# A change to a kernel

A Trainium2 kernel in raw Bass. Each change is traced through the code before it is run; then its result is given, and at the end why.

## The inputs

From the reference program:

~~~python
D_MODEL = 1024
BATCH = 1
SEQ = 256
DEPTH = 1
PLE_DIM = 256
D_POOL = 512
POOL_WINDOWS = (2, 4, 8, 16)
N_POOL_GROUPS = len(POOL_WINDOWS)
POOL_GROUP = D_POOL // N_POOL_GROUPS
D_ATTN = D_MODEL - D_POOL
N_HEADS = 8
HEAD_DIM = D_ATTN // N_HEADS
MOBA_BLOCK = 256
MOBA_TOPK = 3
Q_CHUNK = 32
NUM_BUCKETS = 32
MAX_DISTANCE = 128
D_FF = 2816
CONV_WIDTH = 3
EPS = 1e-6
D_IN = D_POOL + 3 * D_ATTN
DEPTH_2 = 2
N_MEM = 256
N_MIXERS = 3
HEAD_DIM_2 = 64
MIX_HEADS = 12
MIX_WIDTH = MIX_HEADS * HEAD_DIM_2
XA_HEADS = 4
XA_WIDTH = XA_HEADS * HEAD_DIM_2
OUT_IN = MIX_WIDTH + XA_WIDTH
ROPE_THETA = 500000.0
ROT_DIM = HEAD_DIM_2 // 4
LN_EPS = 1e-5
RMS_EPS = 1e-6
DEEPNORM_ALPHA = (2.0 * DEPTH_2) ** 0.25
DEEPNORM_BETA = (8.0 * DEPTH_2) ** -0.25
NSA_KV_HEADS = 4
NSA_GROUP = MIX_HEADS // NSA_KV_HEADS
NSA_KV_WIDTH = NSA_KV_HEADS * HEAD_DIM_2
CMP_LEN = 32
CMP_STRIDE = 16
CMP_HIDDEN = 128
SEL_BLOCK = 64
SEL_TOPK = 16
WINDOW = 512
NSA_QBLOCK = 32
MLA_Q_RANK = 256
def setup_inputs(seed=0):
    out = dict(first_inputs(seed))
    for name, value in second_inputs(seed + 1).items():
        if name != "x":
            out[name + "_2"] = value
    return out
def setup_inputs(seed=0):
    import zlib
    import numpy as np
    out = dict(_drawn_inputs(seed))
    spreads = {}
    factors = {'conv_b': 3.584,
     'nsa_cmp_pe_2': 6.227,
     'mla_q_norm_2': 8.0,
     'mla_kv_norm_2': 8.0,
     'moe_b_grp_2': 6.314,
     'moe_b_exp_2': 8.0}
    for name, (base, spread) in spreads.items():
        noise = np.random.default_rng([zlib.crc32(name.encode()), seed]).standard_normal(out[name].shape)
        drawn = base * np.exp(spread * noise) if base else spread * noise
        out[name] = __import__('jax').numpy.asarray(drawn.astype(out[name].dtype))
    for name, factor in factors.items():
        out[name] = (out[name] * factor).astype(out[name].dtype)
    return out
~~~

## The kernel

This version passes the check below. Parts that the changes do not touch are left out, as marked.

~~~python
from contextlib import ExitStack
import numpy as np
import concourse.bass as bass
from concourse import mybir
F32 = mybir.dt.float32
F32R = mybir.dt.float32r
I32 = mybir.dt.int32
ALU = mybir.AluOpType
ACT = mybir.ActivationFunctionType
AX = mybir.AxisListType
T, D = 256, 1024
KC = 8
BIG = 1.0e30
DFF = 2816
NJ = DFF // 128
# ... lines 16 to 21 left out
    parts, rest = [], 2.0 * np.pi
    for _ in range(4):
# ... lines 24 to 61 left out
C_ID, C_MASK, C_COK, C_INV, C_CNT, C_RANK, C_FLIP, C_UP, C_ONE, C_IOTA = 0, 128, 384, 414, 438, 502, 506, 634, 762, 890
C_TWO = C_IOTA + CAP
C_ALL = C_TWO + CAP
class Queue:
# ... lines 66 to 68 left out
    def wait(self, *toks):
        for tok in toks:
            if tok is None:
                continue
            if isinstance(tok, list):
                self.wait(*tok)
                continue
            sem, n = tok
            if self.seen.get(sem.name, 0) < n:
                self.seen[sem.name] = n
                self.ops.append(("wait", sem, n))
    def do(self, fn, *toks, inc=True):
        self.wait(*toks)
        if self.serial and self.count:
            self.wait((self.sem, self.count))
        if not inc:
            self.ops.append(("op", fn, None, 0))
            return None
        self.count += 1
        self.ops.append(("op", fn, self.sem, 1))
        return (self.sem, self.count)
    def dma(self, fn, sem, *toks):
        self.wait(*toks)
        self.ops.append(("op", fn, sem, 16))
    def emit(self, eng, ops=None):
        for op in self.ops if ops is None else ops:
# ... lines 95 to 105 left out
            else:
                ins = op[1](eng)
                if op[2] is not None:
                    ins.then_inc(op[2], op[3])
class Place:
    made = []
    def __init__(self, ap):
        self.ap, self.free = ap, []
        Place.made.append(self)
class Slot:
    def __init__(self, ap, sems):
        self.ap, self.halves = ap, [Place(ap[:, 0:2048]), Place(ap[:, 2048:4096])]
        for h, s in zip(self.halves, sems):
# ... lines 119 to 122 left out
    free = property(None, give)
class Ring:
    def __init__(self, places):
        self.places, self.at = places, 0
    def take(self):
        p = self.places[self.at % len(self.places)]
        self.at += 1
        return p
def build(nc, ins, out, const, onehot, scratch):
    ctx = ExitStack()
    Place.made.clear()
    with ctx:
        def sb(name, shape, dt=F32):
            return ctx.enter_context(nc.sbuf_tensor(name, shape, dt))
        def sem(name):
            return ctx.enter_context(nc.semaphore(name))
        PE, V, S, G, SP = (Queue(sem(n)) for n in ("s_pe", "s_dve", "s_act", "s_pool", "s_sp"))
        G.serial = V.serial = S.serial = True
        banks = [Place(ctx.enter_context(nc.psum_tensor(f"ps{i}", [128, 512], F32))) for i in range(8)]
        work = Ring(banks[0:4])
        acc = banks[4:8]
# ... lines 144 to 151 stand in the diff
            ahead.extend(got)
        def fork(count, tok, short, long):
            queues = (PE, V, S, G, SP)
# ... lines 155 to 161 stand in the diff
            ends = []
            for path in (short, long):
                for q, (c, seen, _) in zip(queues, start):
                    q.count, q.seen, q.ops = c, dict(seen), []
                for r, a in zip(rings, at):
                    r.at = a
                for p, f in zip(Place.made, free):
                    p.free = list(f)
                for h, n in zip([h for p in slots for h in p.halves], n0):
                    h.n = n
# ... lines 172 to 178 stand in the diff
                two = [e[0][k] for e in ends]
                q.count = max(c for c, _, _ in two) + 1
                if q is SP:
                    q.count -= 1
                else:
                    for c, _, ops in two:
# ... lines 185 to 188 left out
            for p in Place.made:
                p.free = list(join)
            return join
# ... lines 192 to 198 stand in the diff
                       h.free if halves else [o.free for o in sl.halves])
                h.n += 16
                toks.append((h.sem, h.n))
            sl.free = []
            return sl, toks
        def cols(w, kc, n0, n):
            return (lambda a: a[:, 0:kc * n].rearrange("p (c n) -> p c n", c=kc),
                    w[:, n0:n0 + n].rearrange("(c p) n -> p c n", p=128))
# ... lines 207 to 212 stand in the diff
        cst = sb("cst", [128, C_ALL])
        colv = sb("colv", [128, 112])
        gains = [Place(sb(f"gain{i}", [128, D])) for i in range(2)]
        for i, g in enumerate(gains):
            g.sem, g.n = sem(f"s_g{i}"), 0
        with ExitStack() as same:
# ... lines 219 to 224 stand in the diff
        Tb = Ring([Place(sb(f"PT{i}", [128, 512])) for i in range(3)])
        small = sb("small", [128, 1600])
        mkT = sb("mkT", [128, 2, 2, T])
        mv = sb("mv", [128, 2, 2, T])
        wge = sb("wge", [128, 2, KC, 20])
# ... lines 230 to 239 left out
        ar_at = [0]
        def ar(n):
            a = arena[:, ar_at[0]:ar_at[0] + n]
            ar_at[0] += n
            assert ar_at[0] <= 12360
            return a
        G_MIX, G_FFN, PSC, QN, KN, CW, CB = 0, 8, 16, 20, 22, 23, 89
        s_x, s_cst, s_mem, s_small = sem("s_x"), sem("s_cst"), sem("s_mem"), sem("s_small")
        s_early, s_bias, s_out = sem("s_early"), sem("s_bias"), sem("s_out")
# ... lines 249 to 254 stand in the diff
        rb = ar(384)
        pes = ar(128)
        btab = ar(8 * 256).rearrange("p (h s) -> p h s", h=8)
        posi = sm(3).bitcast(I32)
        SP.dma(lambda e: e.dma_start(x[:, :, :], ins["x"][0].rearrange("(t p) d -> p t d", p=128)), s_x)
        SP.dma(lambda e: e.dma_start(mem, ins["mem_2"][0].rearrange("(t p) d -> p t d", p=128)), s_mem)
        S.dma(lambda e: e.dma_start(cst[:, :], const), s_cst)
        early = 0
        at = 0
# ... lines 264 to 273 left out
        NROWS = at
# ... lines 275 to 287 left out
        T_cst, T_x, T_mem = (s_cst, 16), (s_x, 16), (s_mem, 16)
# ... lines 289 to 302 left out
        def gain(i, row):
            g = gains[i]
            SP.dma(lambda e, a=g.ap, r=row: e.dma_start(a[:, :], r.partition_broadcast(128)), g.sem, g.free)
# ... lines 306 to 318 left out
        def evac(dst, src, tok, scale=None, eng=None):
            if eng is None:
                flip[0] ^= 1
                eng = "S" if flip[0] else "V"
            if eng == "S":
                if scale is None:
                    return S.do(lambda e: e.copy(dst, src), tok)
                return S.do(lambda e: e.mul(dst, src, scale), tok)
# ... lines 327 to 332 stand in the diff
                bk = work.take()
                PE.wait(tok, bk.free, T_cst)
                for q in range(4):
# ... lines 336 to 342 stand in the diff
                        kc = 2 * c + q
                        k = V.do(lambda e, b=bk.ap, q=q, kc=kc: e.tensor_scalar(
                            dst[:, kc, :], b[:, q * 256:q * 256 + 256], gcol[:, kc:kc + 1], None, ALU.mult),
                            d, T_col, *dfree)
                bk.free = [k]
                toks.append(k)
            return toks
        def rms_turn(src, tok, gcol, dst, dfree=()):
            for t in range(2):
                a = S.do(lambda e, t=t: e.activation(z[:, t, :], src[:, t, :], ACT.Square,
                                                     accum_out=sq[:, t:t + 1]), tok)
            r = rsqrt(rstd[:, 0:2], sq[:, 0:2], 1e-6, 1.0 / D, a)
            for t in range(2):
                k = V.do(lambda e, t=t: e.tensor_scalar(z[:, t, :], src[:, t, :], rstd[:, t:t + 1], None, ALU.mult), r)
            return turn(z, dst, k, gcol, dfree)
        def lin_tok(lT, ltok, kcs, w, n0, n, use):
            sl, wt = stream(cols(w, kcs, n0, n))
            wv = wview(sl, kcs, n)
            for t in range(2):
                bk = work.take()
                PE.wait(ltok, bk.free, wt)
                for k in range(kcs):
                    d = PE.do(lambda e, b=bk.ap, k=k, t=t: e.matmul(
                        b[:, 0:n], lT[:, k, t * 128:t * 128 + 128], wv[:, k, :],
                        start=(k == 0), stop=(k == kcs - 1)), inc=(k == kcs - 1))
                bk.free = [use(t, bk.ap, d)]
            sl.free = [d]
            return d
        def lin_feat(lT, ltok, kcs, w, n0, n, use):
            sl, wt = stream(cols(w, kcs, n0, n))
            wv = wview(sl, kcs, n)
            for c in range(n // 256):
                bk = work.take()
                PE.wait(ltok, bk.free, wt)
                for q in range(2):
                    for k in range(kcs):
                        d = PE.do(lambda e, b=bk.ap, k=k, q=q, c=c: e.matmul(
                            b[:, q * 256:q * 256 + 256], wv[:, k, (2 * c + q) * 128:(2 * c + q) * 128 + 128],
                            lT[:, k, :], start=(k == 0), stop=(k == kcs - 1)), inc=(q == 1 and k == kcs - 1))
# ... lines 382 to 390 stand in the diff
            r = rsqrt(rstd[:, 2:4], sq[:, 4:6], 1e-6, 1.0 / D, a)
            res = []
            for t in range(2):
                k = V.do(lambda e, t=t: e.scalar_tensor_tensor(
                    z[:, t, :], z[:, t, :], rstd[:, 2 + t:3 + t], g.ap[:, :], ALU.mult, ALU.mult), r, gtok)
                k2 = G.do(lambda e, t=t: e.tensor_tensor(x[:, t, :], x[:, t, :], z[:, t, :], ALU.add), k)
# ... lines 397 to 415 left out
        def layer_norm(i, jn):
            gg, gt = gain(0, ins["ln_g_2"][i, jn])
            gb, bt = gain(1, ins["ln_b_2"][i, jn])
# ... lines 419 to 433 left out
        def attention(jobs, ready, pair_out):
            n = len(jobs)
            for i in range(n + 3):
# ... lines 437 to 478 left out
                if 2 <= i <= n + 1:
# ... lines 480 to 483 left out
                    for o, (q, s) in enumerate(todo):
                        d = PE.do(lambda e, o=o, q=q, s=s, b=bk.ap, P=j["P"].ap: e.transpose(
                            b[:, o * 128:o * 128 + 128], P[:, q * 256 + s * 128:q * 256 + s * 128 + 128], ident),
                            inc=(o == len(todo) - 1))
# ... lines 488 to 492 left out
                if i >= 3:
# ... lines 494 to 501 left out
                    for o, (l, r) in enumerate(mm):
                        d = PE.do(lambda e, o=o, l=l, r=r, b=ob.ap, hp=hp, t=t, n=len(mm): e.matmul(
                            b[hp:hp + 64, t * 128:t * 128 + 128], l, r, start=(o == 0), stop=(o == n - 1)),
                            inc=(o == len(mm) - 1))
# ... lines 506 to 518 left out
        bk = work.take()
        PE.wait(T_early, T_cst)
        d1 = PE.do(lambda e, b=bk.ap: e.transpose(b[:, 0:NROWS], rows[0:NROWS, :], ident[0:NROWS, 0:NROWS]))
        T_col = V.do(lambda e, b=bk.ap: e.tensor_copy(colv[:, 0:NROWS], b[:, 0:NROWS]), d1)
        bk.free = [T_col]
# ... lines 524 to 548 left out
        def rope(x1, x2, k, lo, hi, heads, tmp, tok, p=128):
# ... lines 550 to 561 left out
        a = G.do(lambda e: e.memset(relx[32:33, :], 1.0))
        bk = work.take()
        d = PE.do(lambda e, b=bk.ap: e.matmul(b[0:8, 0:384], relx[0:33, :], oh[0:33, :], start=True, stop=True),
                  T_early, a, bk.free)
        k = V.do(lambda e, b=bk.ap: e.tensor_copy(rb[0:8, :], b[0:8, 0:384]), d)
        bk.free = [k]
# ... lines 568 to 579 stand in the diff
            bk.free = [k]
            T_bias.append(k)
        peT = sm(64)
        bk = work.take()
        d = PE.do(lambda e, b=bk.ap: e.transpose(b[:, 0:64], pes[0:64, :], ident[0:64, 0:64]), bk.free)
        T_peT = V.do(lambda e, b=bk.ap: e.tensor_copy(peT, b[:, 0:64]), d)
# ... lines 586 to 592 stand in the diff
            w = ins["mem_w_kv_2"][i]
            def keep_k(c, b, tok, i=i):
                k = evac(mkT[:, i, :, :], b[:, :].rearrange("p (c t) -> p c t", c=2), tok)
                T_mk.append(k)
                return k
            def keep_v(t, b, tok, i=i):
                k = evac(mv[:, i, t, :], b[:, 0:256], tok)
                T_mk.append(k)
# ... lines 601 to 628 stand in the diff
            r, c = 64 * (h % 2), h // 2
            bt = btab[:, h, 128:256] if t == 0 else btab[:, h, :]
# ... lines 631 to 637 stand in the diff
        attention(pair_jobs(8, moba), toks["q"] + toks["k"] + toks["v"], moba_out)
        for g in range(4):
            src, tok = uT[:, g, :], toks["u"]
            for s in range(g + 1):
                sh = 1 << s
                dst = (pA, pB)[s % 2]
                k1 = V.do(lambda e, d=dst, c=src, sh=sh: e.tensor_copy(d[:, 0:sh], c[:, 0:sh]), tok)
                k2 = V.do(lambda e, d=dst, c=src, sh=sh: e.tensor_tensor(
                    d[:, sh:T], c[:, sh:T], c[:, 0:T - sh], ALU.add))
                src, tok = dst, [k1, k2]
            cn = cst[:, C_CNT + g * 16:C_CNT + g * 16 + 16]
            V.do(lambda e, c=src, cn=cn: e.tensor_tensor(c[:, 0:16], c[:, 0:16], cn, ALU.mult), tok)
            k1 = V.do(lambda e, c=src, g=g: e.tensor_scalar(c[:, 16:T], c[:, 16:T], 0.5 ** (g + 1), None, ALU.mult))
            k1 = V.do(lambda e, c=src, g=g: e.tensor_tensor(uT[:, g, :], c, uT[:, g, :], ALU.subtract), k1)
# ... lines 652 to 658 stand in the diff
        yk = []
        def keep_y(t, hf, b, tok):
# ... lines 661 to 711 stand in the diff
            d = PE.do(lambda e, b=bk.ap, q=q: e.transpose(
# ... lines 713 to 735 stand in the diff
            k = keep_sq(o // 2, o % 2, acc[o].ap, d)
# ... lines 737 to 747 stand in the diff
                         ins["w_ple"][0].rearrange("(c p) n -> p c n", p=128)))
        wv = wview(sl, 2, 1024)
        for o in range(4):
            t, hf = o // 2, o % 2
            bk = work.take()
            PE.wait(bk.free, wt, T_pT)
# ... lines 754 to 761 left out
            T_x3.append(G.do(lambda e, t=t, hs=hs: e.tensor_tensor(x[:, t, hs], x[:, t, hs], sgm[:, t, hs], ALU.add),
                             a, T_x2T))
        sl.free = [d]
        def cross(i, xqT, tok):
            def make(h, t):
                r, c = 64 * (h % 2), h // 2
# ... lines 768 to 774 stand in the diff
        def turn_cols(src, c0, chunks, dst, tok, scale=None, step=128):
            res = []
            for c in range(0, chunks, 2):
                bk = work.take()
                PE.wait(bk.free, tok)
                m = min(2, chunks - c)
                for q in range(2 * m):
                    cc, t = c + q // 2, q % 2
                    a = src[:, t, c0 + cc * step:c0 + cc * step + 128]
                    d = PE.do(lambda e, b=bk.ap, q=q, a=a: e.transpose(b[:, q * 128:q * 128 + 128], a, ident),
                              inc=(q == 2 * m - 1))
# ... lines 786 to 813 left out
        def moe(i, tok, after):
            T_xT = turn(x, hT, tok)
            bk = work.take()
            PE.wait(bk.free, T_xT, T_small)
# ... lines 818 to 869 left out
            def unit(kind, ex):
                w = ins[{"g": "moe_w_gate_2", "u": "moe_w_up_2", "d": "moe_w_down_2"}[kind]][i, ex]
                n = w.shape[1]
# ... lines 873 to 878 stand in the diff
                assert todo.pop(0) == (kind, ex)
                sl, wt = stream(*unit(kind, ex), halves=True)
                return sl, wt, wview(sl, 4, 1024) if kind == "d" else wview(sl, KC, 512)
            def short():
                todo[:] = order
                ur, yb = Ring(banks[0:2]), banks[2:4]
# ... lines 885 to 896 left out
                def gather(p, hf):
# ... lines 898 to 908 left out
                    def keep():
                        v = xg.ap.rearrange("p (e k h s) -> p h k e s", e=2, k=KC, h=2)
                        b4 = bk.ap[:, :].rearrange("p (c e s) -> p c e s", c=4, e=2)
                        part = [[v[:, h, 4 * hf:4 * hf + 4, ee, :] for h in range(2)] for ee in range(2)]
                        for ee, (hi, lo) in enumerate(part):
                            k = S.do(lambda e, hi=hi, ee=ee: e.copy(hi, b4[:, :, ee, :]), d, xg.free)
                        V.wait(k)
                        for ee, (hi, lo) in enumerate(part):
                            k = V.do(lambda e, hi=hi, lo=lo, ee=ee: e.tensor_tensor(
                                lo, b4[:, :, ee, :], hi.bitcast(F32), ALU.subtract))
                        bk.free = [k]
                        ks.append(k)
# ... lines 921 to 931 left out
                parts, dn, cut = [], {}, [0]
                def split():
                    ex, r = divmod(cut[0], 8)
                    if ex == 16:
                        return
                    kind, j = "gu"[r // 4], r % 4
                    cut[0] += 1
                    if j == 0:
                        if kind == "u" and ex:
                            dn[ex - 1] = weights("d", ex - 1)
                        now[:] = weights(kind, ex)
                    sl, wt, wv = now
                    wt = wt[j // 2]
                    pc = pieces.take()
                    hi, lo = pc.ap
                    src = wv[:, 2 * j:2 * j + 2, :]
                    a = S.do(lambda e: e.copy(hi[:, :, :], src), wt, pc.free)
                    k = V.do(lambda e: e.tensor_tensor(lo[:, :, :], src, hi[:, :, :].bitcast(F32), ALU.subtract), a, wt)
                    if j % 2:
                        sl.halves[j // 2].free = [k]
                    parts.append((pc, k))
                now = []
                def down(ex, hd, kh):
                    sl, wt, wv = dn.pop(ex) if ex in dn else weights("d", ex)
# ... lines 956 to 959 left out
                    for f in range(4):
                        PE.wait(wt[f // 2])
# ... lines 962 to 980 left out
                def scatter(p, ye, ky, bt, kb):
                    PE.wait(ky, kb)
                    if p == 0:
                        PE.wait(*[b.free for b in acc])
# ... lines 985 to 999 left out
                for ex in range(16):
# ... lines 1001 to 1048 left out
                    if more:
                        keep = gather(p + 1, 1)
# ... lines 1051 to 1061 left out
            def long():
# ... lines 1063 to 1070 left out
                def down(ex, hd, toks_h, sl, wt, wv):
                    PE.wait(wt, *toks_h)
                    if ex == 0:
                        PE.wait(*[b.free for b in acc])
# ... lines 1075 to 1122 left out
            for o in range(4):
                a = add_stats(o // 2, o % 2, acc[o].ap, ends)
                fin.append(a)
            for o in range(4):
# ... lines 1127 to 1133 stand in the diff
        qT2 = ar(6 * T).rearrange("p (c t) -> p c t", c=6)
# ... lines 1135 to 1155 stand in the diff
            k = rope(h12[:, :, 0:8], h12[:, :, 8:16], t, 0, 8, [12], tq, pv)
            for b0 in (1280, 1792):
                h4 = pj[:, t, b0:b0 + 256].rearrange("p (h d) -> p h d", h=4)
# ... lines 1159 to 1176 left out
        for kv in range(2):
            src = ins["nsa_cmp_w1_2"][0, kv].rearrange("(l d) h -> d l h", d=64)
            sl, wt = stream(*[(lambda a, hf=hf: a[hf * 64:hf * 64 + 64, :].rearrange("p (l h) -> p l h", l=32), src)
                              for hf in range(2)])
            wv = wview(sl, 32, 128)
            b2 = [work.take(), work.take()]
            PE.wait(wt, T_kc, b2[0].free, b2[1].free)
            for l in range(32):
                for hf in range(2):
                    d = PE.do(lambda e, b=b2[hf].ap, hf=hf, l=l, kv=kv, wv=wv: e.matmul(
                        b[:, 0:45].rearrange("p (c n) -> p c n", c=3), wv[hf * 64:hf * 64 + 64, l, :],
                        kvT[hf * 64:hf * 64 + 64, kv, :, l:l + 225:16], start=(l == 0), stop=(l == 31)),
                        inc=(l == 31))
            sl.free = [d]
            for hf in range(2):
                a = V.do(lambda e, b=b2[hf].ap, hf=hf: e.tensor_copy(hs[:, hf, :], b[:, 0:45]), d)
                b2[hf].free = [a]
                a = S.do(lambda e, hf=hf, kv=kv: e.activation(hid[:, kv, hf, :], hs[:, hf, 0:30], ACT.Silu,
                                                             bias=hs[:, hf, 30:31]), a)
# ... lines 1196 to 1208 left out
        bk = work.take()
# ... lines 1210 to 1214 left out
        bk.free = [T_kcT]
        pc = [ar(180).rearrange("p (h n) -> p h n", h=12) for _ in range(2)]
# ... lines 1217 to 1260 left out
        def nsa(h, t):
# ... lines 1262 to 1264 left out
            return dict(
                S=[(q, ksT[r:r + 64, kv + 1 - h % 2, 0:w], w, mk, sgt[:, t, 3 * h + 1:3 * h + 2]),
                   (q, kwT[r:r + 64, kv + 1 - h % 2, 0:w], w, mk, sgt[:, t, 3 * h + 2:3 * h + 3])],
                v=[[pj[:, s, 1536 + kv * 64:1536 + kv * 64 + 64] for s in range(2)],
# ... lines 1269 to 1275 stand in the diff
        attention(pair_jobs(12, nsa), [*T_q, *T_ks, *T_kw, *pv, *T_cm, *T_kc], mix_out)
        cross(0, xqT, T_xq)
# ... lines 1278 to 1284 stand in the diff
        ar_at[0] = 0
        hds = Ring([Place(ar(1024)) for _ in range(2)])
        gbcs = Ring([Place(ar(256)) for _ in range(2)])
        tms = Ring([Place(ar(256)) for _ in range(3)])
        gT = ar(256)
        xgs = Ring([Place(a[:, :]) for a in xgr])
        pieces = Ring([Place(a) for a in zip(whr, wlr)])
        yes = Ring([Place(yT[:, 4 * i:4 * i + 4, :].rearrange("p c t -> p (c t)")) for i in range(2)])
        six = [Place(t.ap[:, h:h + 256]) for t in Tb.places for h in (0, 256)]
        bts, hds1, tms1 = Ring(six[0:3]), Ring(six[3:5]), Ring(six[5:6])
        w_m = ins["mla_w_in_2"][0]
# ... lines 1296 to 1305 stand in the diff
        ckT = ar(T).rearrange("p (c t) -> p c t", c=1)
        xqT2 = ar(2 * T).rearrange("p (c t) -> p c t", c=2)
        qks = [Place(ar(768).rearrange("p (t h d) -> p t h d", t=2, h=4)) for _ in range(2)]
        trq = [ar(64).rearrange("p (h d) -> p h d", h=4) for _ in range(4)]
        vm = ar(2 * 768).rearrange("p (t h d) -> p t h d", t=2, h=12)
        qT3 = ar(12 * T).rearrange("p (h t) -> p h t", h=12)
        kT3 = ar(12 * T).rearrange("p (h t) -> p h t", h=12)
        assert ar_at[0] <= 12360
        pv2 = []
        for n0, n in ((0, 512), (512, 160)):
            def keep_pm(t, b, tok, n0=n0, n=n):
# ... lines 1317 to 1323 stand in the diff
        S.wait(jk.free)
        for t in range(2):
            for n, (c0, w) in enumerate(((0, 256), (256, 128))):
                a = S.do(lambda e, t=t, n=n, c0=c0, w=w: e.activation(
                    jk.ap[:, 0:w], pm[:, t, c0:c0 + w], ACT.Square, accum_out=sqm[:, n, t:t + 1]), pv2)
        jk.free = [a]
# ... lines 1330 to 1340 left out
        bk = work.take()
# ... lines 1342 to 1348 left out
        bk.free = [k]
        T_cq.append(k)
        bk = work.take()
# ... lines 1352 to 1357 left out
        bk.free = [k]
# ... lines 1359 to 1363 left out
        for piece in range(3):
            for kind in range(2):
# ... lines 1366 to 1395 left out
                dst = qT3 if kind == 0 else kT3
# ... lines 1397 to 1415 left out
        T_xa = join(1)
# ... lines 1417 to 1419 left out
        SP.wait((s_out, 16))
# ... lines 1421 to 1453 left out
    cst, onehot = constants()
# ... lines 1455 to 1460 left out
~~~

## The check

Each version is built for the chip and then run in the instruction-level simulator with its race detector on. The run must end, and the outputs must be finite and agree with the reference within bounds. A version can fail by a data race, a semaphore race, a deadlock, NaN or inf, wrong values, a read of memory that it has not written, or a refusal by the build. The simulator fills memory that was never written with NaN and refuses most reads of bytes that still belong to an earlier tile.

## Change 1, to the kernel above

~~~diff
--- before.py
+++ after.py
@@ -144,8 +144,12 @@
         NSLOT = 5
         slots = []
         for i in range(NSLOT):
+            if i == NSLOT - 2:
+                with ExitStack() as same:
+                    cuts = Ring([Place([same.enter_context(nc.sbuf_tensor(f"{n}{j}", [128, 1024], F32R))
+                                        for n in ("phi", "plo")]) for j in range(4)])
             slots.append(Slot(sb(f"w{i}", [128, 4096]), (sem(f"s_wa{i}"), sem(f"s_wb{i}"))))
-        wring = Ring(slots)
+        wring, mring = Ring(slots[:NSLOT - 2]), Ring(slots)
         ahead = []
         def fetch(units):
             got = [stream(*u, halves=h) for u, h in units]
@@ -155,7 +159,7 @@
             for q in queues:
                 q.wait(tok)
             start = [(q.count, dict(q.seen), q.ops) for q in queues]
-            rings = (wring, work, Lb, Pb, Tb)
+            rings = (wring, mring, cuts, work, Lb, Pb, Tb)
             at = [r.at for r in rings]
             free = [list(p.free) for p in Place.made]
             n0, pre = [h.n for p in slots for h in p.halves], list(ahead)
@@ -172,7 +176,7 @@
                 ahead[:] = pre
                 path()
                 ends.append(([(q.count, q.seen, q.ops) for q in queues], [h.n for p in slots for h in p.halves],
-                             wring.at, list(ahead)))
+                             wring.at, mring.at, list(ahead)))
             assert ends[0][1:] == ends[1][1:]
             join = []
             for k, q in enumerate(queues):
@@ -192,7 +196,7 @@
         def stream(*parts, halves=False):
             if ahead:
                 return ahead.pop(0)
-            sl = wring.take()
+            sl = (mring if halves else wring).take()
             toks = []
             for h, (dst, src) in zip(sl.halves, parts):
                 SP.dma(lambda e, d=dst(sl.ap), s=src: e.dma_start(d, s), h.sem,
@@ -207,6 +211,8 @@
         def wview(sl, kc, n):
             return sl.ap[:, 0:kc * n].rearrange("p (c n) -> p c n", c=kc)
         x = sb("x", [128, 2, D])
+        with ExitStack() as same:
+            hTr, yTr = (same.enter_context(nc.sbuf_tensor(n, [128, KC, T], F32R)) for n in ("hTr", "yTr"))
         hT = sb("hT", [128, KC, T])
         yT = sb("yT", [128, KC, T])
         z = sb("z", [128, 2, D])
@@ -219,6 +225,8 @@
             xgr = [same.enter_context(nc.sbuf_tensor(f"xgr{i}", [128, 2048], F32R)) for i in range(2)]
             whr = [same.enter_context(nc.sbuf_tensor(f"whr{i}", [128, 2, 512], F32R)) for i in range(4)]
             wlr = [same.enter_context(nc.sbuf_tensor(f"wlr{i}", [128, 2, 512], F32R)) for i in range(4)]
+        with ExitStack() as same:
+            h2h, h2l = (same.enter_context(nc.sbuf_tensor(n, [128, NJ, T], F32R)) for n in ("h2h", "h2l"))
         arena = sb("arena", [128, 12360])
         Lb = Ring([Place(sb(f"L{i}", [128, 512])) for i in range(2)])
         Pb = Ring([Place(sb(f"P{i}", [128, 512])) for i in range(3)])
@@ -249,6 +257,7 @@
         ar_at[0] = 0
         mem = ar(2 * D).rearrange("p (t d) -> p t d", t=2)
         memT = ar(KC * T).rearrange("p (c t) -> p c t", c=KC)
+        qk1 = ar(8 * T).rearrange("p (g t) -> p g t", g=8)
         rows = ar(128)
         relx = ar(8)
         oh = ar(384)
@@ -327,6 +336,80 @@
             if scale is None:
                 return V.do(lambda e: e.tensor_copy(dst, src), tok)
             return V.do(lambda e: e.tensor_scalar(dst, src, scale, None, ALU.mult), tok)
+        def evac2(dst, src, tok, scale=None):
+            hi, lo = dst
+            if scale is None:
+                a = S.do(lambda e: e.copy(hi, src), tok)
+                return V.do(lambda e: e.tensor_tensor(lo, src, hi.bitcast(F32), ALU.subtract), a)
+            a = S.do(lambda e: e.mul(hi, src, scale), tok)
+            return V.do(lambda e: e.scalar_tensor_tensor(lo, src, scale, hi.bitcast(F32), ALU.mult, ALU.subtract), a)
+        plan, cutq = [], []
+        def split():
+            if not plan:
+                return
+            u = plan[0]
+            if u["at"] == 0:
+                u["sl"], u["wt"] = stream(*u["parts"])
+            j, m, sl, pc = u["at"], u["m"], u["sl"], cuts.take()
+            hi, lo = (a[:, 0:m] for a in pc.ap)
+            src = sl.ap[:, j * m:j * m + m]
+            a = S.do(lambda e: e.copy(hi, src), u["wt"], pc.free)
+            k = V.do(lambda e: e.tensor_tensor(lo, src, hi.bitcast(F32), ALU.subtract), a, u["wt"])
+            u["at"] += 1
+            if u["at"] == u["n"]:
+                sl.free = [k]
+                plan.pop(0)
+            cutq.append((pc, k))
+        def start(units):
+            plan.extend(dict(parts=p, m=m, n=n, at=0) for p, m, n in units)
+            for _ in range(4):
+                split()
+        def by_cols(w, n0, n):
+            return [cols(w, KC, n0, n)], 2 * n, KC // 2
+        def three(out, l, r, first, last, group=False, inc=False):
+            for i, (a, b) in enumerate(((0, 0), (0, 1), (1, 0))):
+                d = PE.do(lambda e, a=a, b=b, i=i: e.matmul(out, l[a], r[b], start=first and i == 0, stop=last and i == 2,
+                                                            skip_group_check=group), inc=inc and i == 2)
+            return d
+        def tok3(pair, ltok, n, use):
+            bks = [work.take() for _ in range(2)]
+            PE.wait(ltok, *[b.free for b in bks])
+            for j in range(KC // 2):
+                pc, k = cutq.pop(0)
+                PE.wait(k)
+                ds = []
+                for t in range(2):
+                    for q in range(2):
+                        d = three(bks[t].ap[:, 0:n], [a[:, 2 * j + q, t * 128:t * 128 + 128] for a in pair],
+                                  [a[:, q * n:q * n + n] for a in pc.ap], j == 0 and q == 0, j == 3 and q == 1, inc=q == 1)
+                    ds.append(d)
+                pc.free = [d]
+                split()
+            for t in range(2):
+                bks[t].free = [use(t, bks[t].ap, ds[t])]
+            return d
+        def feat3(pair, ltok, n, chunk, use):
+            bks = [work.take() for _ in range(2)]
+            PE.wait(ltok, *[b.free for b in bks])
+            for j in range(KC // 2):
+                pc, k = cutq.pop(0)
+                PE.wait(k)
+                ds = []
+                for c in range(2):
+                    for h in range(2):
+                        for q in range(2):
+                            o = q * n + chunk(c, h)
+                            d = three(bks[c].ap[:, h * 256:h * 256 + 256], [a[:, o:o + 128] for a in pc.ap],
+                                      [a[:, 2 * j + q, :] for a in pair], j == 0 and q == 0 and h == 0,
+                                      j == 3 and q == 1 and h == 1, True, inc=h == 1 and q == 1)
+                    ds.append(d)
+                pc.free = [d]
+                split()
+            for c in range(2):
+                bks[c].free = [use(c, bks[c].ap, ds[c])]
+            return d
+        def pairs(c, h):
+            return (2 * c + h) * 128
         def turn(src, dst, tok, gcol=None, dfree=()):
             toks = []
             for c in range(4):
@@ -336,7 +419,15 @@
                     kc, t = 2 * c + q // 2, q % 2
                     d = PE.do(lambda e, b=bk.ap, q=q, kc=kc, t=t: e.transpose(
                         b[:, q * 128:q * 128 + 128], src[:, t, kc * 128:kc * 128 + 128], ident), inc=(q == 3))
-                if gcol is None:
+                if isinstance(dst, tuple):
+                    if gcol is None:
+                        k = evac2([a[:, 2 * c:2 * c + 2, :] for a in dst],
+                                  bk.ap[:, :].rearrange("p (c t) -> p c t", c=2), d)
+                    else:
+                        for q in range(2):
+                            k = evac2([a[:, 2 * c + q, :] for a in dst], bk.ap[:, q * 256:q * 256 + 256], [d, T_col],
+                                      gcol[:, 2 * c + q:2 * c + q + 1])
+                elif gcol is None:
                     k = evac(dst[:, 2 * c:2 * c + 2, :], bk.ap[:, :].rearrange("p (c t) -> p c t", c=2), [d, *dfree])
                 else:
                     for q in range(2):
@@ -382,9 +473,9 @@
                 bk.free = [use(c, bk.ap, d)]
             sl.free = [d]
             return d
-        def out_proj(lT, ltok, w, use):
+        def out_proj(pair, ltok, use):
             for hf in range(2):
-                d = lin_tok(lT, ltok, KC, w, hf * 512, 512, lambda t, b, tok, hf=hf: use(t, hf, b, tok))
+                d = tok3(pair, ltok, 512, lambda t, b, tok, hf=hf: use(t, hf, b, tok))
             return d
         def rms_add(g, gtok, ytoks, ss):
             a = V.do(lambda e: e.tensor_reduce(sq[:, 4:6], ss, AX.X, ALU.add), ytoks)
@@ -568,12 +659,12 @@
         S.dma(lambda e: e.dma_start(scratch, rb[0:8, :]), s_bias, k)
         for h in range(8):
             src = bass.AP(scratch.tensor, scratch.offset + h * 384, [[1, 128], [1, 256]])
-            S.dma(lambda e, h=h, src=src: e.dma_start(yT[:, h, :], src), s_bias, (s_bias, 16))
+            S.dma(lambda e, h=h, src=src: e.dma_start(qk1[:, h, :], src), s_bias, (s_bias, 16))
         T_bias = []
         for c in range(4):
             bk = work.take()
             d = PE.do(lambda e, b=bk.ap, c=c: e.matmul(
-                b[:, :], cst[:, C_FLIP:C_FLIP + 128], yT[:, 2 * c:2 * c + 2, :], start=True, stop=True),
+                b[:, :], cst[:, C_FLIP:C_FLIP + 128], qk1[:, 2 * c:2 * c + 2, :], start=True, stop=True),
                 (s_bias, 16 * 9), T_cst, bk.free)
             k = V.do(lambda e, b=bk.ap, c=c: e.tensor_copy(
                 btab[:, 2 * c:2 * c + 2, :], b[:, :].rearrange("p (h s) -> p h s", h=2)), d)
@@ -586,7 +677,7 @@
         bk.free = [T_peT]
         cbias = sm(30).rearrange("p (t n) -> p t n", t=2)
         T_cb = V.do(lambda e: e.tensor_scalar(cbias, cok, -1.0, BIG, ALU.add, ALU.mult))
-        T_hT = rms_turn(x, T_x, colv[:, G_MIX:G_MIX + 8], hT)
+        T_hT = rms_turn(x, T_x, colv[:, G_MIX:G_MIX + 8], (hTr, yTr))
         T_memT = turn(mem, memT, T_mem)
         T_mk = []
         for i in range(2):
@@ -601,28 +692,40 @@
                 return k
             lin_feat(memT, T_memT, KC, w, 0, 256, keep_k)
             T_mem_done = lin_tok(memT, T_memT, KC, w, 256, 256, keep_v)
-        w_in = ins["w_in"][0]
+            if i == 0:
+                w_in, w_up, w_down, w_n = ins["w_in"][0], ins["w_up"][0], ins["w_down"][0], ins["nsa_w_in_2"][0]
+                start([by_cols(w_in, n0, 512) for n0 in (512, 1024, 1536, 0)]
+                      + [by_cols(ins["w_out"][0], n0, 512) for n0 in (0, 512)]
+                      + [([(lambda a, gv=gv: a[:, 0:4096].rearrange("p (c n) -> p c n", c=8)[:, :, gv * 256:gv * 256 + 256],
+                            w_up[:, gv * DFF + u * 256:gv * DFF + u * 256 + 256].rearrange("(c p) n -> p c n", p=128))
+                           for gv in range(2)], 1024, 4) for u in range(NJ // 2)]
+                      + [([(lambda a, n=n: a[:, 0:n * 1024].rearrange("p (c n) -> p c n", c=n),
+                            w_down[u * 512:u * 512 + n * 128, :].rearrange("(c p) n -> p c n", p=128))], 1024, n)
+                         for u, n in ((u, min(4, NJ - 4 * u)) for u in range(6))]
+                      + [by_cols(ins["w_ple_gate"][0], n0, 512) for n0 in (0, 512)]
+                      + [by_cols(w_n, c * 512, 512 if c < 5 else 36) for c in range(6)]
+                      + [by_cols(ins["w_out_2"][0], n0, 512) for n0 in (0, 512)])
         uT = ar(4 * T).rearrange("p (g t) -> p g t", g=4)
         pA = ar(T)
         pB = ar(T)
-        qT = ar(4 * T).rearrange("p (g t) -> p g t", g=4)
-        kT = ar(4 * T).rearrange("p (g t) -> p g t", g=4)
+        qT, kT = qk1[:, 0:4, :], qk1[:, 4:8, :]
         vt = ar(2 * 512).rearrange("p (t d) -> p t d", t=2)
         toks = {"u": [], "q": [], "k": [], "v": []}
         def keep(dst, key, scale=None):
             def use(c, b, tok):
-                k = evac(dst[:, 2 * c:2 * c + 2, :], b[:, :].rearrange("p (c t) -> p c t", c=2), tok, scale)
+                k = evac(dst[:, 2 * c:2 * c + 2, :], b[:, :].rearrange("p (c t) -> p c t", c=2),
+                         [tok, T_bias], scale)
                 toks[key].append(k)
                 return k
             return use
-        lin_feat(hT, T_hT, KC, w_in, 512, 512, keep(qT, "q", -0.125))
-        lin_feat(hT, T_hT, KC, w_in, 1024, 512, keep(kT, "k"))
+        feat3((hTr, yTr), T_hT, 512, pairs, keep(qT, "q", -0.125))
+        feat3((hTr, yTr), T_hT, 512, pairs, keep(kT, "k"))
         def keep_vt(t, b, tok):
             k = evac(vt[:, t, :], b[:, :], tok)
             toks["v"].append(k)
             return k
-        lin_tok(hT, T_hT, KC, w_in, 1536, 512, keep_vt)
-        lin_feat(hT, T_hT, KC, w_in, 0, 512, keep(uT, "u"))
+        tok3((hTr, yTr), T_hT, 512, keep_vt)
+        feat3((hTr, yTr), T_hT, 512, pairs, keep(uT, "u"))
         T_y = []
         def moba(h, t):
             w = 128 * (t + 1)
@@ -631,7 +734,7 @@
             return dict(S=[(qT[r:r + 64, c, t * 128:t * 128 + 128], kT[r:r + 64, c, 0:w], w, bt, None)],
                         v=[[vt[:, s, h * 64:h * 64 + 64] for s in range(2)]])
         def moba_out(p, b, tok):
-            k = evac(yT[:, 4 + p, :], b[:, 0:256], tok)
+            k = evac2([yTr[:, 4 + p, :], hTr[:, 4 + p, :]], b[:, 0:256], tok)
             T_y.append(k)
             return k
         V.wait(T_bias)
@@ -652,7 +755,7 @@
             bk = work.take()
             d = PE.do(lambda e, b=bk.ap, g=g: e.matmul(b[:, 0:256], wpool[:, g, :], uT[:, g, :], start=True, stop=True),
                       k1, T_small, bk.free)
-            k = S.do(lambda e, b=bk.ap, g=g: e.mul(yT[:, g, :], b[:, 0:256], colv[:, PSC + g:PSC + g + 1]), d, T_col)
+            k = evac2([yTr[:, g, :], hTr[:, g, :]], bk.ap[:, 0:256], [d, T_col], colv[:, PSC + g:PSC + g + 1])
             bk.free = [k]
             T_y.append(k)
         g0, gt0 = gain(0, ins["g_mix_post"][0])
@@ -661,51 +764,42 @@
             k = keep_sq(t, hf, b, tok)
             yk.append(k)
             return k
-        out_proj(yT, T_y, ins["w_out"][0], keep_y)
+        out_proj((yTr, hTr), T_y, keep_y)
         T_x1 = rms_add(g0, gt0, yk, ss4)
-        T_h2 = rms_turn(x, T_x1, colv[:, G_FFN:G_FFN + 8], hT)
+        T_h2 = rms_turn(x, T_x1, colv[:, G_FFN:G_FFN + 8], (hTr, yTr))
         ar_at[0] = 0
-        h2T = ar(NJ * T).rearrange("p (j t) -> p j t", j=NJ)
-        cbs = Ring([Place(ar(T)) for _ in range(3)])
-        gbs = Ring([Place(ar(T)) for _ in range(2)])
+        ar_at[0] = 2 * NJ * T
         pT = ar(2 * T).rearrange("p (c t) -> p c t", c=2)
-        pin = ar(2 * 256).rearrange("p (t d) -> p t d", t=2)
+        ar_at[0] = 0
         sgm = ar(2 * D).rearrange("p (t d) -> p t d", t=2)
+        zf = z[:, :, :].rearrange("p t d -> p (t d)")
+        cbs = Ring([Place(zf[:, i * T:i * T + T]) for i in range(3)])
+        gbs = Ring([Place(zf[:, (3 + i) * T:(3 + i) * T + T]) for i in range(3)])
+        pin = zf[:, 6 * T:8 * T].rearrange("p (t d) -> p t d", t=2)
         s_p = sem("s_p")
-        SP.dma(lambda e: e.dma_start(pin, ins["p"][0, 0].rearrange("(t p) d -> p t d", p=128)), s_p, yk)
-        w_up = ins["w_up"][0]
+        SP.dma(lambda e: e.dma_start(pin, ins["p"][0, 0].rearrange("(t p) d -> p t d", p=128)), s_p, T_h2)
         T_f = []
         for u in range(NJ // 2):
-            sl, wt = stream(
-                (lambda a: a[:, 0:4096].rearrange("p (c n) -> p c n", c=8)[:, :, 0:256],
-                 w_up[:, u * 256:u * 256 + 256].rearrange("(c p) n -> p c n", p=128)),
-                (lambda a: a[:, 0:4096].rearrange("p (c n) -> p c n", c=8)[:, :, 256:512],
-                 w_up[:, DFF + u * 256:DFF + u * 256 + 256].rearrange("(c p) n -> p c n", p=128)))
-            wv = wview(sl, 8, 512)
-            for q in range(2):
+            def conv(q, b, d, u=u):
                 j = 2 * u + q
-                bk = work.take()
-                PE.wait(bk.free, wt, T_h2)
-                for gv in range(2):
-                    for k in range(KC):
-                        d = PE.do(lambda e, b=bk.ap, gv=gv, k=k, q=q, wv=wv: e.matmul(
-                            b[:, gv * 256:gv * 256 + 256], wv[:, k, gv * 256 + q * 128:gv * 256 + q * 128 + 128],
-                            hT[:, k, :], start=(k == 0), stop=(k == KC - 1)), inc=(gv == 1 and k == KC - 1))
                 cb, gb = cbs.take(), gbs.take()
                 w = [colv[:, CW + i * NJ + j:CW + i * NJ + j + 1] for i in range(3)]
                 bias = colv[:, CB + j:CB + j + 1]
-                a = S.do(lambda e, b=bk.ap, c=cb.ap, w=w, bias=bias: e.activation(
-                    c, b[:, 0:256], ACT.Identity, bias=bias, scale=w[2]), d, cb.free, yk)
-                a = V.do(lambda e, b=bk.ap, c=cb.ap, w=w: e.scalar_tensor_tensor(
+                c, g = cb.ap, gb.ap
+                a = S.do(lambda e: e.activation(c, b[:, 0:256], ACT.Identity, bias=bias, scale=w[2]), d, cb.free, yk)
+                a = V.do(lambda e: e.scalar_tensor_tensor(
                     c[:, 1:T], b[:, 0:T - 1], w[1], c[:, 1:T], ALU.mult, ALU.add), a)
-                a = V.do(lambda e, b=bk.ap, c=cb.ap, w=w: e.scalar_tensor_tensor(
+                a = V.do(lambda e: e.scalar_tensor_tensor(
                     c[:, 2:T], b[:, 0:T - 2], w[0], c[:, 2:T], ALU.mult, ALU.add), a)
-                a = S.do(lambda e, c=cb.ap, g=gb.ap: e.activation(g, c, ACT.Gelu_apprx_tanh), a, gb.free)
+                a = S.do(lambda e: e.activation(g, c, ACT.Gelu_apprx_tanh), a, gb.free)
                 cb.free = [a]
-                a = V.do(lambda e, b=bk.ap, g=gb.ap, j=j: e.tensor_tensor(h2T[:, j, :], g, b[:, 256:512], ALU.mult), a)
-                gb.free, bk.free = [a], [a]
+                free = V.do(lambda e: e.tensor_tensor(g, g, b[:, 256:512], ALU.mult), a)
+                a = S.do(lambda e: e.copy(h2h[:, j, :], g), free)
+                a = G.do(lambda e: e.tensor_tensor(h2l[:, j, :], g, h2h[:, j, :].bitcast(F32), ALU.subtract), a)
+                gb.free = [a]
                 T_f.append(a)
-            sl.free = [d]
+                return free
+            feat3((hTr, yTr), T_h2, 512, lambda c, h: h * 256 + c * 128, conv)
         bk = work.take()
         PE.wait((s_p, 16), bk.free)
         for q in range(4):
@@ -713,23 +807,16 @@
                 b[:, q * 128:q * 128 + 128], pin[:, q % 2, (q // 2) * 128:(q // 2) * 128 + 128], ident), inc=(q == 3))
         T_pT = evac(pT, bk.ap[:, :].rearrange("p (c t) -> p c t", c=2), d)
         bk.free = [T_pT]
-        w_down = ins["w_down"][0]
-        for u in range(6):
-            n = min(4, NJ - 4 * u)
-            sl, wt = stream((lambda a, n=n: a[:, 0:n * 1024].rearrange("p (c n) -> p c n", c=n),
-                             w_down[u * 512:u * 512 + n * 128, :].rearrange("(c p) n -> p c n", p=128)))
-            wv = wview(sl, n, 1024)
-            for c in range(n):
-                j = 4 * u + c
-                PE.wait(wt, T_f[j])
-                if j == 0:
-                    PE.wait(*[b.free for b in acc])
-                for o in range(4):
-                    t, hf = o // 2, o % 2
-                    d = PE.do(lambda e, o=o, t=t, hf=hf, j=j, c=c, wv=wv: e.matmul(
-                        acc[o].ap[:, :], h2T[:, j, t * 128:t * 128 + 128], wv[:, c, hf * 512:hf * 512 + 512],
-                        start=(j == 0), stop=(j == NJ - 1)), inc=(o == 3))
-            sl.free = [d]
+        PE.wait(*[b.free for b in acc])
+        for j in range(NJ):
+            pc, k = cutq.pop(0)
+            PE.wait(k, T_f[j])
+            for o in range(4):
+                t, hf = o // 2, o % 2
+                d = three(acc[o].ap[:, :], [a[:, j, t * 128:t * 128 + 128] for a in (h2h, h2l)],
+                          [a[:, hf * 512:hf * 512 + 512] for a in pc.ap], j == 0, j == NJ - 1, inc=o == 3)
+            pc.free = [d]
+            split()
         g1, gt1 = gain(1, ins["g_ffn_post"][0])
         fk = []
         for o in range(4):
@@ -737,11 +824,11 @@
             acc[o].free = [k]
             fk.append(k)
         T_x2 = rms_add(g1, gt1, fk, ss4)
-        T_x2T = turn(x, hT, T_x2)
+        T_x2T = turn(x, (hTr, yTr), T_x2)
         def keep_sg(t, hf, b, tok):
             k = S.do(lambda e: e.activation(sgm[:, t, hf * 512:hf * 512 + 512], b[:, :], ACT.Sigmoid), tok)
             return k
-        out_proj(hT, T_x2T, ins["w_ple_gate"][0], keep_sg)
+        out_proj((hTr, yTr), T_x2T, keep_sg)
         T_sg = (S.sem, S.count)
         T_x3 = []
         sl, wt = stream((lambda a: a[:, 0:2048].rearrange("p (c n) -> p c n", c=2),
@@ -768,7 +855,7 @@
                 return dict(S=[(xqT[r:r + 64, c, t * 128:t * 128 + 128], mkT[r:r + 64, i, c, :], 256, None, None)],
                             v=[[mv[:, i, s, h * 64:h * 64 + 64] for s in range(2)]])
             def fin(p, b, tok2):
-                k = evac(yT[:, 6 + p, :], b[:, 0:256], tok2)
+                k = evac2([yTr[:, 6 + p, :], hTr[:, 6 + p, :]], b[:, 0:256], tok2)
                 T_y.append(k)
                 return k
             attention(pair_jobs(4, make), [*tok, *T_mk], fin)
@@ -873,6 +960,10 @@
                 return [(lambda a, h=h: a[:, h * 2048:h * 2048 + 2048].rearrange("p (c n) -> p c n", n=n),
                          w[h * (w.shape[0] // 2):(h + 1) * (w.shape[0] // 2), :].rearrange("(c p) n -> p c n", p=128))
                         for h in range(2)]
+            assert not plan and not cutq
+            for sl in slots[NSLOT - 2:]:
+                sl.free = [c.free for c in cuts.places]
+            mring.at = 0
             fetch([(unit(*u), True) for u in order[:NSLOT]])
             todo = list(order)
             def weights(kind, ex):
@@ -1127,7 +1218,7 @@
                 acc[o].free = [fin[o]]
             return layer_norm(i, 1)
         T_y.clear()
-        T_xT = turn(x, hT, T_x3)
+        T_xT = turn(x, (hTr, yTr), T_x3)
         ar_at[0] = 0
         NP = 2600
         pj = ar(2 * NP).rearrange("p (t n) -> p t n", t=2)
@@ -1135,21 +1226,21 @@
         xqT = ar(2 * T).rearrange("p (c t) -> p c t", c=2)
         ksT = ar(5 * T).rearrange("p (c t) -> p c t", c=5)
         kwT = ar(5 * T).rearrange("p (c t) -> p c t", c=5)
-        kvT = ar(6 * T).rearrange("p (k c t) -> p k c t", k=2, c=3)
-        PcT = [z[:, h // 4, (h % 4) * T:(h % 4) * T + T] if h < 8 else hT[:, h - 8, :] for h in range(12)]
+        kvf = ar(6 * T)
+        kvT = kvf.rearrange("p (k c t) -> p k c t", k=2, c=3)
+        PcT = [z[:, h // 4, (h % 4) * T:(h % 4) * T + T] if h < 8 else kvf[:, (h - 8) * T:(h - 7) * T] for h in range(12)]
         PcT2 = [z[:, c // 2, (c % 2) * 512:(c % 2) * 512 + 512].rearrange("p (h t) -> p h t", h=2) if c < 4
-                else hT[:, 2 * c - 8:2 * c - 6, :] for c in range(6)]
+                else kvf[:, (c - 4) * 512:(c - 3) * 512].rearrange("p (h t) -> p h t", h=2) for c in range(6)]
         tmp4 = [sm(96) for _ in range(4)]
         pv = []
         T_ar = [T_x3[-1]]
-        w_n = ins["nsa_w_in_2"][0]
         for c in range(6):
             n = 512 if c < 5 else 36
             def keep_pj(t, b, tok, c=c, n=n):
                 k = evac(pj[:, t, c * 512:c * 512 + n], b[:, 0:n], [tok, *T_ar])
                 pv.append(k)
                 return k
-            lin_tok(hT, T_xT, KC, w_n, c * 512, n, keep_pj)
+            tok3((hTr, yTr), T_xT, n, keep_pj)
         for t in range(2):
             h12 = pj[:, t, 0:768].rearrange("p (h d) -> p h d", h=12)
             tq = [a.rearrange("p (h d) -> p h d", h=12) for a in tmp4]
@@ -1269,7 +1360,7 @@
                    [pj[:, s, 2048 + kv * 64:2048 + kv * 64 + 64] for s in range(2)]],
                 extra=[(kcm[1][0:NCMP, kv, :], PcT[h][0:NCMP, t * 128:t * 128 + 128])])
         def mix_out(p, b, tok):
-            k = evac(yT[:, p, :], b[:, 0:256], tok)
+            k = evac2([yTr[:, p, :], hTr[:, p, :]], b[:, 0:256], tok)
             T_y.append(k)
             return k
         V.wait(T_gate)
@@ -1278,7 +1369,7 @@
         def join(i):
             def use(t, hf, b, tok):
                 return add_stats(t, hf, b, tok)
-            out_proj(yT, list(T_y), ins["w_out_2"][i], use)
+            out_proj((yTr, hTr), list(T_y), use)
             return layer_norm(i, 0)
         T_xa = join(0)
         T_mixed = list(T_xa)
@@ -1296,10 +1387,10 @@
         u_uq = (lambda a: a[:, 0:2304].rearrange("p (c n) -> p c n", c=2),
                 ins["mla_w_uq_2"][0].rearrange("(c p) n -> p c n", p=128))
         u_ukv = (lambda a: a[:, 0:1536], ins["mla_w_ukv_2"][0])
-        T_xb = moe(0, T_xa, [[cols(w_m, KC, 0, 512)], [cols(w_m, KC, 512, 160)], [u_uq], [u_ukv],
-                             [cols(ins["w_out_2"][1], KC, 0, 512)]])
+        T_xb = moe(0, T_xa, [[cols(w_m, KC, 0, 512)], [cols(w_m, KC, 512, 160)], [cols(ins["w_out_2"][1], KC, 0, 512)]])
         T_y.clear()
-        T_xT = turn(x, hT, T_xb)
+        T_xT = turn(x, (hTr, yTr), T_xb)
+        start([by_cols(w_m, 0, 512), by_cols(w_m, 512, 160)] + [by_cols(ins["w_out_2"][1], n0, 512) for n0 in (0, 512)])
         ar_at[0] = 0
         pm = ar(2 * 672).rearrange("p (t n) -> p t n", t=2)
         cqT = ar(2 * T).rearrange("p (c t) -> p c t", c=2)
@@ -1317,7 +1408,7 @@
                 k = evac(pm[:, t, n0:n0 + n], b[:, 0:n], [tok, *T_xb])
                 pv2.append(k)
                 return k
-            lin_tok(hT, T_xT, KC, w_m, n0, n, keep_pm)
+            tok3((hTr, yTr), T_xT, n, keep_pm)
         sqm = sm(4).rearrange("p (n t) -> p n t", n=2)
         rsm = sm(4).rearrange("p (n t) -> p n t", n=2)
         jk = Lb.take()
~~~

### Trace

**1. Hunks.**
- `cuts`: 4 places of two F32R [128,1024] tensors, released before slots 3 and 4, so they alias `w3` and `w4`.
- `wring` holds 3 slots and `mring` holds 5; `fork` saves the new rings; `stream` picks its ring by `halves`.
- `hTr`/`yTr` (F32R) alias `hT`/`yT`. `h2h`/`h2l` alias arena[0:11264].
- `qk1` is new in the arena and becomes the bias staging buffer, later `qT`/`kT`.
- New helpers `evac2`, `split`, `start`, `three`, `tok3`, `feat3`; `turn` gets a tuple form; `out_proj` uses `tok3`.
- FFN: `cbs`, `gbs` and `pin` move into `z`; `pT` to arena 11264; `sgm` to arena 0; the down loop runs from `cutq`.
- NSA: `PcT[8:12]` move into `kvf`.
- `moe`: slots 3 and 4 are freed by the cuts; `mring.at = 0`.
- The `after` list of `moe(0)` shrinks to three units; a second `start` follows it.

**2. Space and aliases.** The cuts take 8 × 4 KiB = 32 KiB, exactly `w3` plus `w4`. `hTr`+`yTr` equal `hT`+`yT`. `h2h`+`h2l` take 11264 words, below 12360. `pT` ends at 11776. `qk1` replaces the two 1024-word `ar` calls of `qT` and `kT`, so the first arena phase has the same total. No growth.

**3. First plan against its consumers.** Pieces are planned as w_in 16, w_out 8, w_up 44, w_down 4·5+2 = 22, gate 8, w_n 24, w_out_2[0] 8. The consumers pop q, k, v, u (n0 512, 1024, 1536, 0), then 8, 44, 22, 8, 24, 8 in the same order. `assert not plan and not cutq` therefore holds at `moe(0)`. In `by_cols`, m = 2n is two k-chunks, and `q * n` with `2 * j + q` picks the matching chunk. For n = 36, piece j is columns 72j to 72j+72 of the slot, consistent with `cols`.

**4. PSUM flags in `feat3`.** Only `j == 0 and q == 0 and h == 0` starts. The Trainium skill page "PSUM — Partial Sum Buffer" states that this clears the bits of the whole bank, so the first h = 1 matmul overwrites its own columns 256:512. The two groups use disjoint columns, which is the idiom that page allows. In `tok3` each bank has one group.

**5. Cut reuse.** `split` waits on `pc.free`, set to the last matmul `d` just before the `split()` that retakes that piece. The queue is 4 deep and the ring is 4, so the piece taken is the one just freed. `sl.free = [k]` is set at the unit's last piece, three units before `wring` returns to that slot. The `w_ple` stream is traced after the eighth gate split, with w_n c = 0 fully cut, and takes the next slot normally.

**6. `qk1` overwritten by q and k.** The flip matmuls read it; `keep` now waits `[tok, T_bias]`, and each `T_bias` copy waited on its matmul. Ordered.

**7. `z` reuse in the FFN.** `pin` is written after `T_h2`; the last `T_h2` token follows the last transpose of `z`. `cb` is written after a matmul that waited on `T_h2`. `keep_sq` after the down loop waits on a matmul that waited `T_f[21]`, and the `pin` transposes precede it on PE. `sgm` overwrites `h2h` only after `T_x2T`, downstream of the down matmuls. `conv` orders its ScalarE and VectorE reads of one bank through the chain `a`, so no bank is shared at once.

**8. `PcT[8:12]` in `kvf`.** The readers of `kvT` are the compression matmuls; the writers of `PcT` are left out.

**9. What does `moe(0)` leave in `ahead`?** The line passing `after` to `fetch` is left out. `fork` compares `list(ahead)` at the ends of both paths, and the old list named the next five streams in order: w_m 0:512, w_m 512:672, `u_uq`, `u_ukv`, w_out_2[1] 0:512. So `after` is a prefetch that `stream` hands back first-in first-out: `if ahead: return ahead.pop(0)`, ignoring its `parts`.

The new list is A = `cols(w_m, KC, 0, 512)`, B = `cols(w_m, KC, 512, 160)`, C = `cols(ins["w_out_2"][1], KC, 0, 512)`, in the three `wring` slots.

**10. Streams after `moe(0)`, by hand.**
- `start` runs 4 splits: unit w_m 0:512 pops A. Correct.
- First `tok3` (n = 512) runs 4 splits: unit w_m 512:672 pops B. Correct.
- Second `tok3` (n = 160) runs 4 splits: unit w_out_2[1] 0:512 pops C. Correct, because the plan runs one unit ahead of its consumer.
- `ahead` is now empty. `u_uq` and `u_ukv` come later and stream afresh from `wring`. Their call lines are left out; both names are defined as (dst, src) parts, the form `stream` takes.
- `join(1)`: first `tok3` consumes the C pieces and splits w_out_2[1] 512:1024, streamed fresh; the second consumes those. The plan is empty at `moe(1)`.

The new order matches. The fresh streams take slots whose `free` was set by the last split of A, of B and of C.

**11. Cuts after `moe(0)` against slots 3 and 4.** Inside `moe`, `mring` loads expert weights into `w3` and `w4`, read in `short` by `split` copies (gate, up) and by matmuls (down). The second `start` writes `phi0`..`plo3` with waits `u["wt"]` and `pc.free`. `fork` ends with `p.free = list(join)` for every place in `Place.made`; the cuts are places, so `pc.free` is the join of all queues but SP. That covers all readers in both paths. Every expert DMA was waited on by its reader before the join.

**12. Prefetch slots against `mring`.** The `after` units go through `wring` into slots 0 to 2 while `mring` still cycles over all five. With 48 units from `mring.at = 0`, units 45, 46, 47 land in slots 0, 1, 2. The prefetch waits `[o.free for o in sl.halves]`. If it is traced before those slots' last readers set `free`, it would overwrite live weights. When `after` is fetched, and `wring.at` at that point, are decided in lines left out. If it is traced at the end of each path, each `free` is current. After the join the slot frees are replaced by `join`, and the DMA tokens remain in `ahead`.

**13. Entry of `moe`.** `sl.free = [c.free for c in cuts.places]` makes DMAs into `w3`/`w4` wait for the last matmuls on the cuts. `turn(x, hT, tok)` writes under the name `hT` after `layer_norm`, downstream of the out-projection that read `hTr`.

**14. Operands and precision.** F32R writes by ScalarE copy and VectorE subtract feed matmuls with both operands F32R. New forms include `e.mul` with a column scale into F32R and a GpSimd subtract into `h2l`, all in SBUF. Whether the build accepts a GpSimd F32R output, or F32R matmuls with N = 36, the Trainium skill does not say. The three products drop only lo·lo. `evac2` ignores `dfree`, and no printed tuple call passes one. `moba_out` overwrites `hTr`/`yTr` chunks 4 to 7 after attention matmuls, which follow the u projection on PE; the page "TensorE: Matmul & The Clock Gate" states matmuls complete in program order.

**15. Weighing.** No printed line shows a certain fault. The riskiest new access is the rewrite of the cuts over `w3`/`w4` after `moe(0)`, closed by `p.free = list(join)`. The open items are the prefetch timing of step 12, the `kvf` reuse of step 8 and the F32R forms of step 14. The version is expected to pass.

Verdict before the run: it passes the check (chance of passing: 62 in 100).

### Result

The version failed with a data race.

~~~text
PsumBankConflict: PSUM bank conflict (core 0): DVE READ(ps3) and the earlier Activation READ(ps3) both use PSUM bank 3, partitions 0-31, and nothing orders them: the earlier instruction is Activation instruction #42 and engine DVE is only synchronized with Activation instructions through #41.
Prior Instruction I-14406 : ACT Activation wait:S[s_act]>=4 out=[dt.float32r@hTr_set+256:[[2048, 128], [1, 256]]] in=[dt.float32@ps3_set+256:[[512, 128], [1, 256]], 0, dt.float32@colv_set+1:[[112, 128], [1, 1]], 0] func=ActivationFunctionType.Identity  update:S[s_act]++1
Current Instruction I-10251 : DVE TensorScalarPtr wait:S[s_dve]>=34 out=[dt.float32r@yTr_set:[[2048, 128], [1, 256]]] in=[dt.float32@ps3_set:[[512, 128], [1, 256]], dt.float32@colv_set:[[112, 128], [1, 1]], dt.float32@hTr_set:[[2048, 128], [1, 256]]] op0=AluOpType.mult reverse0=False op1=AluOpType.subtract reverse1=False apply_transpose=False is_tensor_scalar_addr=False is_scalar_tensor_tensor=True is_tensor_tensor_scan=False negate_second_output=False  update:S[s_dve]++1
~~~

## Trying a fix

The message names two reads of PSUM bank 3. The earlier is Activation #42, the scaled write of `hTr` chunk 1 from columns 256:512 with gain column 1. The current one is the DVE subtract into `yTr` chunk 0 from columns 0:256, synchronized only through Activation #41, the write of chunk 0. Both come from the tuple branch of `turn` with `gcol`, added by the change. Its `q` loop calls `evac2` twice on one bank: ScalarE q=0, VectorE q=0 waiting for that, ScalarE q=1 waiting for `[d, T_col]` and not for VectorE q=0. The last two may overlap, and disjoint columns do not help. One repair is to order ScalarE q=1 after VectorE q=0. Carrying `k` into the second call does so locally; the printed `evac2` calls elsewhere appear once per bank. The same branch serves `T_h2`.

~~~diff
--- before.py
+++ after.py
@@ -425,6 +425,7 @@
                                   bk.ap[:, :].rearrange("p (c t) -> p c t", c=2), d)
                     else:
+                        k = None
                         for q in range(2):
-                            k = evac2([a[:, 2 * c + q, :] for a in dst], bk.ap[:, q * 256:q * 256 + 256], [d, T_col],
+                            k = evac2([a[:, 2 * c + q, :] for a in dst], bk.ap[:, q * 256:q * 256 + 256], [d, T_col, k],
                                       gcol[:, 2 * c + q:2 * c + q + 1])
                 elif gcol is None:
~~~

Each bank is now read by ScalarE, VectorE, ScalarE, VectorE, each waiting for the one before, and `bk.free` still holds the last VectorE token. `Queue.wait` skips the initial `None`. The added wait points to an instruction traced earlier, so it closes no cycle, and no storage grows. The first run stopped early, so later faults may have been hidden: the GpSimd write into `h2l`, the cuts aliasing `w3` and `w4`, and the prefetch in `moe(0)`. These keep the chance moderate. Chance of passing: 72 in 100.

The patched version passed the check.

The run confirms that ordering the second ScalarE read after the first VectorE read clears the report, and that nothing it hid fails the check; the patched version was not run on a chip. The patch cures the fault. It gives up the overlap of those two reads of one bank, which is what had to go; all of the change stays. How often `attention` calls its output function on one bank stands in lines left out, so for those `evac2` calls the statement "once per bank" rests on the passing run and not on printed code.

## Why change 1 failed

The deciding rule is in the Trainium skill page "PSUM — Partial Sum Buffer": two engines on one bank × quadrant collide, read against read and disjoint columns included. A chip would be harmed when they overlap: status 1004 and wrong read data. Before the change the `gcol` branch of `turn` read each bank with VectorE alone, whose queue is serial, so its two reads of a bank needed no order against a second reading engine.

The trace in hindsight. No step visited the PSUM readers of the tuple branch of `turn`. Step 1 listed "`turn` gets a tuple form"; step 14 returned to `evac2` only for operand legality and `dfree`, and step 15 left it out of the open items. Step 7 asked the right question of `conv` ("no bank is shared at once") but never of `evac2`, where the chain ScalarE then VectorE orders the bank inside one call only. So step 15's "No printed line shows a certain fault" is false, and its riskiest access is not the one that failed. Step 14's "all in SBUF" holds for the GpSimd subtract but not for the `e.mul` of `evac2`, whose source is a PSUM bank.

Step 5 is loose: `sl.free` is set at a unit's last piece, and the slot is retaken by the third stream after the unit's own, with two streams between; these need not be planned units, as with `mem_w_kv_2` and `w_ple`. The counts of steps 2 and 3 hold. The trace named no second fault; the patched version leaves its open items unchanged and passes the check.

To carry over. When a helper that accesses PSUM from both ScalarE and VectorE is called more than once on the same bank and the same 32-partition quadrant, list the waits across calls: each access of the second call must be ordered against every access of the first call that another engine makes, read against read and disjoint columns included.
